# A change to a kernel

A Trainium2 kernel in Tile. Each change is traced through the code before it is run; then its result is given, and at the end why.

## The reference

~~~python
import math
import jax
import jax.numpy as jnp
from jax import lax
import numpy as np
D_MODEL = 2048
BATCH = 1
SEQ = 256
DEPTH = 2
N_MIXERS = 2
N_A_LAYERS = (DEPTH + 1) // 2
N_B_LAYERS = DEPTH // 2
EPS = 1e-6
NEG = -1e30
A_HEAD_DIM = 128
A_HEADS_PER_GROUP = 4
A_PATTERNS = ((128, 1), (512, 4), (2048, 16))
A_N_GROUPS = len(A_PATTERNS)
A_HEADS = A_HEADS_PER_GROUP * A_N_GROUPS
A_QKV_W = A_HEADS * A_HEAD_DIM
A_OUT_W = A_HEADS_PER_GROUP * A_HEAD_DIM
QBLK = 128
CHUNK = 128
B_GROUPS = 12
B_GROUP_W = 128
B_W = B_GROUPS * B_GROUP_W
MEM_LEN = 256
MEM_HEADS = 4
MEM_HEAD_DIM = 128
MEM_W = MEM_HEADS * MEM_HEAD_DIM
A_IN = 3 * A_QKV_W + MEM_W
A_OUT_IN = A_OUT_W + MEM_W
B_IN = 2 * B_W + MEM_W
B_OUT_IN = B_W + MEM_W
FF = 5632
CONV_W = 3
kernel_name = "hybrid_dilated_sgu_memory_encoder"
def rmsnorm(x, g):
    xf = x.astype(jnp.float32)
    y = xf * lax.rsqrt(jnp.mean(xf * xf, axis=-1, keepdims=True) + EPS)
    return (y * g.astype(jnp.float32)).astype(x.dtype)
def alibi_slopes():
    return (2.0 ** (-8.0 * (np.arange(A_HEADS) + 1) / A_HEADS)).astype(np.float32)
def dilated_window_attention(q, k, v, dilation, n_side, slopes):
    B, S, H, E = q.shape
    L = S // dilation
    nblk = -(-L // QBLK)
    Lp = nblk * QBLK
    W = QBLK + 2 * n_side
    qs = q.reshape(B, L, dilation, H, E)
    ks = k.reshape(B, L, dilation, H, E)
    vs = v.reshape(B, L, dilation, H, E)
    qb = jnp.pad(qs, ((0, 0), (0, Lp - L), (0, 0), (0, 0), (0, 0)))
    qb = qb.reshape(B, nblk, QBLK, dilation, H, E)
    pad_k = ((0, 0), (n_side, n_side + Lp - L), (0, 0), (0, 0), (0, 0))
    kp = jnp.pad(ks, pad_k)
    vp = jnp.pad(vs, pad_k)
    idx = np.arange(nblk)[:, None] * QBLK + np.arange(W)[None, :]
    kb = kp[:, idx]
    vb = vp[:, idx]
    s = jnp.einsum('bnqrhe,bnkrhe->bnrhqk', qb.astype(jnp.float32),
                   kb.astype(jnp.float32)) * (E ** -0.5)
    rel = np.arange(W)[None, :] - n_side - np.arange(QBLK)[:, None]
    band = np.abs(rel) <= n_side
    jk = np.arange(nblk)[:, None] * QBLK - n_side + np.arange(W)[None, :]
    valid = (jk >= 0) & (jk < L)
    mask = band[None, :, :] & valid[:, None, :]
    dist = (np.abs(rel) * dilation).astype(np.float32)
    alibi = -slopes[:, None, None] * dist[None]
    s = s + alibi[None, None, None]
    s = jnp.where(mask[None, :, None, None], s, NEG)
    lse = jax.nn.logsumexp(s, axis=-1)
    p = jnp.exp(s - lse[..., None])
    o = jnp.einsum('bnrhqk,bnkrhe->bnqrhe', p, vb.astype(jnp.float32))
    o = o.reshape(B, Lp, dilation, H, E)[:, :L].reshape(B, S, H, E)
    lse = lse.transpose(0, 1, 4, 2, 3).reshape(B, Lp, dilation, H)[:, :L].reshape(B, S, H)
    return o, lse
def mixer_a(proj):
    B, S, _ = proj.shape
    qkv = proj.reshape(B, S, 3, A_N_GROUPS, A_HEADS_PER_GROUP, A_HEAD_DIM)
    slopes_all = jnp.asarray(alibi_slopes())
    outs, lses = [], []
    for g, (window, dilation) in enumerate(A_PATTERNS):
        n_side = (window // 2) // dilation
        sl = slopes_all[g * A_HEADS_PER_GROUP:(g + 1) * A_HEADS_PER_GROUP]
        o, l = dilated_window_attention(qkv[:, :, 0, g], qkv[:, :, 1, g],
                                        qkv[:, :, 2, g], dilation, n_side, sl)
        outs.append(o)
        lses.append(l)
    outs = jnp.stack(outs)
    wts = jax.nn.softmax(jnp.stack(lses), axis=0)
    comb = jnp.sum(wts[..., None] * outs, axis=0)
    return comb.reshape(B, S, A_OUT_W).astype(proj.dtype)
def mixer_b(proj_uv, v_norm_g, w_s, s_bias):
    B, S, _ = proj_uv.shape
    uv = jax.nn.gelu(proj_uv, approximate=False)
    u, v = uv[..., :B_W], uv[..., B_W:]
    v = rmsnorm(v, v_norm_g)
    vc = v.reshape(B, S // CHUNK, CHUNK, B_GROUPS, B_GROUP_W)
    mixed = jnp.einsum('gpq,bcqge->bcpge', w_s, vc) + s_bias.T[None, None, :, :, None]
    return u * mixed.reshape(B, S, B_W)
def memory_cross_attention(qm, mem_n, w_kv):
    B, S, _ = qm.shape
    M = mem_n.shape[1]
    kv = jnp.einsum('bmd,df->bmf', mem_n, w_kv).reshape(B, M, 2, MEM_HEADS, MEM_HEAD_DIM)
    q = qm.reshape(B, S, MEM_HEADS, MEM_HEAD_DIM).astype(jnp.float32)
    k = kv[:, :, 0].astype(jnp.float32)
    v = kv[:, :, 1].astype(jnp.float32)
    s = jnp.einsum('bshe,bmhe->bhsm', q, k) * (MEM_HEAD_DIM ** -0.5)
    p = jax.nn.softmax(s, axis=-1)
    o = jnp.einsum('bhsm,bmhe->bshe', p, v)
    return o.reshape(B, S, MEM_W).astype(qm.dtype)
def conv_ffn(h, w_up, conv_w, conv_b, w_down):
    a = jnp.einsum('bsd,df->bsf', h, w_up)
    ap = jnp.pad(a, ((0, 0), (1, 1), (0, 0)))
    a = ap[:, :-2] * conv_w[0] + ap[:, 1:-1] * conv_w[1] + ap[:, 2:] * conv_w[2] + conv_b
    gate, val = a[..., :FF], a[..., FF:]
    return jnp.einsum('bsf,fd->bsd', jax.nn.gelu(gate, approximate=False) * val, w_down)
def setup_inputs(seed: int = 0) -> dict:
    key = jax.random.key(seed)
    ks = jax.random.split(key, 20)
    def nrm(k, shape, scale):
        return jax.random.normal(k, shape, jnp.float32) * scale
    D = D_MODEL
    return {
        "x": nrm(ks[0], (BATCH, SEQ, D), 1.0),
        "mem": nrm(ks[1], (BATCH, MEM_LEN, D), 1.0),
        "mix_norm_g": 1.0 + nrm(ks[2], (DEPTH, D), 0.02),
        "ffn_norm_g": 1.0 + nrm(ks[3], (DEPTH, D), 0.02),
        "mem_norm_g": 1.0 + nrm(ks[4], (DEPTH, D), 0.02),
        "w_mem_kv": nrm(ks[5], (DEPTH, D, 2 * MEM_W), D ** -0.5),
        "a_w_in": nrm(ks[6], (N_A_LAYERS, D, A_IN), D ** -0.5),
        "a_w_out": nrm(ks[7], (N_A_LAYERS, A_OUT_IN, D), A_OUT_IN ** -0.5),
        "b_w_in": nrm(ks[8], (N_B_LAYERS, D, B_IN), D ** -0.5),
        "b_v_norm_g": 1.0 + nrm(ks[9], (N_B_LAYERS, B_W), 0.02),
        "b_w_s": nrm(ks[10], (N_B_LAYERS, B_GROUPS, CHUNK, CHUNK), CHUNK ** -0.5),
        "b_s_bias": 1.0 + nrm(ks[11], (N_B_LAYERS, B_GROUPS, CHUNK), 0.02),
        "b_w_out": nrm(ks[12], (N_B_LAYERS, B_OUT_IN, D), B_OUT_IN ** -0.5),
        "ffn_w_up": nrm(ks[13], (DEPTH, D, 2 * FF), D ** -0.5),
        "ffn_conv_w": nrm(ks[14], (DEPTH, CONV_W, 2 * FF), CONV_W ** -0.5),
        "ffn_conv_b": nrm(ks[15], (DEPTH, 2 * FF), 0.02),
        "ffn_w_down": nrm(ks[16], (DEPTH, FF, D), FF ** -0.5),
        "final_norm_g": 1.0 + nrm(ks[17], (D,), 0.02),
    }
def reference(x, mem, mix_norm_g, ffn_norm_g, mem_norm_g, w_mem_kv, a_w_in, a_w_out,
              b_w_in, b_v_norm_g, b_w_s, b_s_bias, b_w_out, ffn_w_up, ffn_conv_w,
              ffn_conv_b, ffn_w_down, final_norm_g):
    for i in range(DEPTH):
        h = rmsnorm(x, mix_norm_g[i])
        mem_n = rmsnorm(mem, mem_norm_g[i])
        j = i // N_MIXERS
        if i % N_MIXERS == 0:
            proj = jnp.einsum('bsd,df->bsf', h, a_w_in[j])
            tok = mixer_a(proj[..., :3 * A_QKV_W])
            mem_out = memory_cross_attention(proj[..., 3 * A_QKV_W:], mem_n, w_mem_kv[i])
            w_out = a_w_out[j]
        else:
            proj = jnp.einsum('bsd,df->bsf', h, b_w_in[j])
            tok = mixer_b(proj[..., :2 * B_W], b_v_norm_g[j], b_w_s[j], b_s_bias[j])
            mem_out = memory_cross_attention(proj[..., 2 * B_W:], mem_n, w_mem_kv[i])
            w_out = b_w_out[j]
        cat = jnp.concatenate([tok, mem_out], axis=-1)
        x = x + jnp.einsum('bsf,fd->bsd', cat, w_out)
        h = rmsnorm(x, ffn_norm_g[i])
        x = x + conv_ffn(h, ffn_w_up[i], ffn_conv_w[i], ffn_conv_b[i], ffn_w_down[i])
    return rmsnorm(x, final_norm_g)
_drawn_inputs = setup_inputs
def setup_inputs(seed=0):
    import zlib
    import numpy as np
    out = dict(_drawn_inputs(seed))
    spreads = {}
    factors = {'mix_norm_g': 3.373,
     'mem_norm_g': 8.0,
     'b_v_norm_g': 27.246,
     'b_s_bias': 29.713,
     'final_norm_g': 7.958,
     'ffn_norm_g': 8.0,
     'ffn_conv_b': 8.0}
    for name, (base, spread) in spreads.items():
        noise = np.random.default_rng([zlib.crc32(name.encode()), seed]).standard_normal(out[name].shape)
        drawn = base * np.exp(spread * noise) if base else spread * noise
        out[name] = jnp.asarray(drawn.astype(out[name].dtype))
    for name, factor in factors.items():
        out[name] = (out[name] * factor).astype(out[name].dtype)
    return out
~~~

## The kernel

This version passes the check below.

~~~python
from contextlib import ExitStack
import concourse.bass as bass
import concourse.tile as tile
from concourse import mybir
from concourse._compat import with_exitstack
from concourse.masks import make_identity
F16 = mybir.dt.float16
F32 = mybir.dt.float32
I32 = mybir.dt.int32
AF = mybir.ActivationFunctionType
ALU = mybir.AluOpType
AX = mybir.AxisListType
P = 128
T = 256
D = 2048
KD = D // P
FF = 5632
FT = FF // P
KC = 4
FG = 512
EPS = 1e-6
NEG = -1e30
NH = 4
NG = 3
BG = 12
E_SCALE = 128 ** -0.5
SLOPES = [2.0 ** (-8.0 * (i + 1) / 12) for i in range(12)]
DILATION = (1, 4, 16)
SIDE = (64, 64, 64)
SW = 64.0
S_CAT = (1.0, 0.25)
S_ACT = 0.125
C_MIX, C_FFN, C_MEM, C_FIN, C_BV, C_CW, C_CB = 0, 32, 64, 96, 112, 124, 124 + 528
C_ALL = C_CB + 176
@with_exitstack
def trunk(ctx: ExitStack, tc: tile.TileContext, xT, memT, par, w, wsT, sbias, out):
    nc = tc.nc
    V, S, PE = nc.vector, nc.scalar, nc.tensor
    pool = ctx.enter_context(tc.tile_pool(name="pool", bufs=1))
    wraw = ctx.enter_context(tc.tile_pool(name="wraw", bufs=3))
    wsp = ctx.enter_context(tc.tile_pool(name="wsp", bufs=4))
    tmp = ctx.enter_context(tc.tile_pool(name="tmp", bufs=2))
    acc = ctx.enter_context(tc.tile_pool(name="acc", bufs=5, space=bass.MemoryType.PSUM))
    misc = ctx.enter_context(tc.tile_pool(name="misc", bufs=3, space=bass.MemoryType.PSUM))
    x = pool.tile([P, KD, T], F32, name="x")
    xs = pool.tile([P, KD, 2 * T], F16, name="xs")
    prm = pool.tile([P, C_ALL], F32, name="prm")
    cw = pool.tile([P, 528], F32, name="cw")
    ident = pool.tile([P, P], F32, name="ident")
    ones = pool.tile([P, P], F32, name="ones")
    km = [pool.tile([P, NH, T], F32, name=f"km{i}") for i in range(2)]
    vm = [pool.tile([P, 2, FG], F32, name=f"vm{i}") for i in range(2)]
    def block(name, g, c):
        raw = wraw.tile([P, KC, FG], F32, name="raw")
        nc.sync.dma_start(out=raw, in_=w[name][g, c])
        hi = wsp.tile([P, KC, FG], F16, name="whi")
        lo = wsp.tile([P, KC, FG], F16, name="wlo")
        S.activation(hi, raw, AF.Copy, scale=SW)
        V.scalar_tensor_tensor(lo, raw, SW, hi, op0=ALU.mult, op1=ALU.subtract)
        return hi, lo
    def project_t(name, g, act, nk, evac):
        ps = [acc.tile([P, 2 * T], F32, name="acc") for _ in range(4)]
        for c in range(nk // KC):
            hi, lo = block(name, g, c)
            for j in range(4):
                for k in range(KC):
                    kk = c * KC + k
                    f = slice(j * P, (j + 1) * P)
                    PE.matmul(ps[j], hi[:, k, f], act[:, kk, :], start=(kk == 0), stop=False)
                    PE.matmul(ps[j][:, T:], lo[:, k, f], act[:, kk, :T], start=False, stop=(kk == nk - 1))
        for j in range(4):
            evac(j, ps[j])
    def project_n(name, g, act, nk, evac):
        ps = [acc.tile([P, FG], F32, name="acc") for _ in range(2)]
        for c in range(nk // KC):
            hi, lo = block(name, g, c)
            for t in range(2):
                for k in range(KC):
                    kk = c * KC + k
                    ah = act[:, kk, t * P:(t + 1) * P]
                    al = act[:, kk, T + t * P:T + (t + 1) * P]
                    PE.matmul(ps[t], ah, hi[:, k, :], start=(kk == 0), stop=False)
                    PE.matmul(ps[t], ah, lo[:, k, :], start=False, stop=False)
                    PE.matmul(ps[t], al, hi[:, k, :], start=False, stop=(kk == nk - 1))
        for t in range(2):
            evac(t, ps[t])
    def join(dst, ps):
        b = tmp.tile([P, T], F32, name="jb")
        S.activation(b, ps[:, T:], AF.Copy)
        V.tensor_tensor(dst, ps[:, :T], b, op=ALU.add)
    def split(dst, src, scale):
        S.activation(dst[:, :, :T], src, AF.Copy, scale=scale)
        V.scalar_tensor_tensor(dst[:, :, T:], src, scale, dst[:, :, :T], op0=ALU.mult, op1=ALU.subtract)
    def rsqrt(dst, mean, n):
        s = tmp.tile([P, n], F32, name=f"rq_s{n}", bufs=1)
        q = tmp.tile([P, n], F32, name=f"rq_q{n}", bufs=1)
        S.activation(s, mean, AF.Sqrt)
        V.reciprocal(dst, s)
        V.tensor_tensor(q, dst, dst, op=ALU.mult)
        V.scalar_tensor_tensor(q, q, -0.5, mean, op0=ALU.mult, op1=ALU.mult)
        V.scalar_tensor_tensor(dst, q, 1.5, dst, op0=ALU.add, op1=ALU.mult)
    def square_part(src, c, part):
        sq = tmp.tile([P, KC, T], F32, name="h")
        S.activation(sq, src[:, c * KC:(c + 1) * KC, :], AF.Square)
        V.tensor_reduce(part[:, c, :], sq.rearrange("p k t -> p t k"), axis=AX.X, op=ALU.add)
    def rstd_of(part):
        ps = misc.tile([P, FG], F32, name="misc")
        for c in range(4):
            PE.matmul(ps[:, :T], ones, part[:, c, :], start=(c == 0), stop=(c == 3))
        mean = tmp.tile([P, T], F32, name="mean", bufs=1)
        V.tensor_scalar(mean, ps[:, :T], 1.0 / D, EPS, op0=ALU.mult, op1=ALU.add)
        r = tmp.tile([P, T], F32, name="rstd")
        rsqrt(r, mean, T)
        return r
    def norm_split(dst, src, part, col):
        r = rstd_of(part)
        for c in range(KD // KC):
            h = tmp.tile([P, KC, T], F32, name="h")
            for k in range(KC):
                kk = c * KC + k
                V.scalar_tensor_tensor(h[:, k, :], src[:, kk, :], prm[:, col + kk:col + kk + 1], r,
                                       op0=ALU.mult, op1=ALU.mult)
            split(dst[:, c * KC:(c + 1) * KC, :], h, 1.0)
    def new_part():
        return tmp.tile([P, 4, T], F32, name="part")
    def mem_kv(i, ms):
        def k_out(j, ps):
            join(km[i][:, j, :], ps)
        def v_out(t, ps):
            S.activation(vm[i][:, t, :], ps, AF.Copy, scale=1.0 / SW)
        project_t(f"kv{i}", 0, ms, KD, k_out)
        project_n(f"kv{i}", 1, ms, KD, v_out)
    def softmax(s, scale, n):
        m = tmp.tile([P, 1], F32, name="sm_m")
        l = tmp.tile([P, 1], F32, name="sm_l")
        r = tmp.tile([P, 1], F32, name="sm_r")
        f = s.rearrange("p n t -> p (n t)")
        V.tensor_reduce(m, f, axis=AX.X, op=ALU.max)
        V.tensor_scalar(m, m, -scale, None, op0=ALU.mult)
        S.activation(f, f, AF.Exp, bias=m, scale=scale, accum_out=l)
        V.reciprocal(r, l)
        V.tensor_scalar(f, f, r, None, op0=ALU.mult)
    def transpose_to(dst, s, n):
        for a in range(0, 2 * n, 4):
            b = min(a + 4, 2 * n)
            ps = misc.tile([P, FG], F32, name="misc")
            for j in range(a, b):
                PE.transpose(ps[:, (j - a) * P:(j - a + 1) * P], s[:, j // 2, (j % 2) * P:(j % 2 + 1) * P], ident)
            S.activation(dst[:, a:b, :], ps[:, :(b - a) * P].rearrange("p (j t) -> p j t", t=P), AF.Copy)
    def mem_attention(i, qm, cat, k0, scale):
        for h in range(NH):
            pT = tmp.tile([P, 2, 2, P], F32, name="mpT", bufs=1)
            for t in range(2):
                ps = misc.tile([P, FG], F32, name="misc")
                PE.matmul(ps[:, :T], qm[:, h, t * P:(t + 1) * P], km[i][:, h, :], start=True, stop=True)
                s = tmp.tile([P, 1, T], F32, name="ms")
                V.tensor_copy(s[:, 0, :], ps[:, :T])
                softmax(s, E_SCALE / (SW * SW), 1)
                transpose_to(pT[:, :, t, :], s, 1)
            ps = misc.tile([P, FG], F32, name="misc")
            for m in range(2):
                PE.matmul(ps[:, :T], vm[i][:, m, h * P:(h + 1) * P], pT[:, m].rearrange("p a t -> p (a t)"),
                          start=(m == 0), stop=(m == 1))
            split(cat[:, k0 + h:k0 + h + 1, :], ps[:, :T].unsqueeze(1), scale)
    def residual(name, act, nk, scale, part):
        def add_out(g):
            def f(j, ps):
                xx = x[:, g * 4 + j, :]
                V.scalar_tensor_tensor(xx, ps[:, :T], scale, xx, op0=ALU.mult, op1=ALU.add)
                V.scalar_tensor_tensor(xx, ps[:, T:], scale, xx, op0=ALU.mult, op1=ALU.add)
            return f
        for g in range(4):
            project_t(name, g, act, nk, add_out(g))
            square_part(x, g, part)
    def ffn(i, part):
        with tc.tile_pool(name=f"ffn{i}", bufs=1) as fp, tc.tile_pool(name=f"fft{i}", bufs=2) as ft:
            act = fp.tile([P, FT, 2 * T], F16, name="act")
            for g in range(FF // FG):
                gate = {}
                for half in range(2):
                    o = ft.tile([P, 4, T], F32, name=f"conv{half}")
                    gate[half] = o
                    def conv(j, ps, half=half, o=o, g=g):
                        a = ft.tile([P, T], F32, name="a")
                        join(a, ps)
                        f = half * FT + g * 4 + j
                        tap = [cw[:, i * 264 + q * 88 + f:i * 264 + q * 88 + f + 1] for q in range(3)]
                        cb = prm[:, C_CB + i * 88 + f:C_CB + i * 88 + f + 1]
                        S.activation(o[:, j, :], a, AF.Identity, bias=cb, scale=tap[1])
                        V.scalar_tensor_tensor(o[:, j, 1:], a[:, :T - 1], tap[0], o[:, j, 1:],
                                               op0=ALU.mult, op1=ALU.add)
                        V.scalar_tensor_tensor(o[:, j, :T - 1], a[:, 1:], tap[2], o[:, j, :T - 1],
                                               op0=ALU.mult, op1=ALU.add)
                    project_t(f"up{i}", 2 * g + half, xs, KD, conv)
                    if half == 0:
                        S.activation(o, o, AF.Gelu)
                V.tensor_tensor(gate[0], gate[0], gate[1], op=ALU.mult)
                split(act[:, g * 4:(g + 1) * 4, :], gate[0], S_ACT)
            residual(f"down{i}", act, FT, 1.0 / (SW * S_ACT), part)
    def mixer_a():
        with tc.tile_pool(name="ma", bufs=1) as mp, tc.tile_pool(name="mat", bufs=2) as mt:
            cat = mp.tile([P, 2 * NH, 2 * T], F16, name="cat")
            qm = mp.tile([P, NH, T], F32, name="qm")
            v = mp.tile([P, 2, NH * NG * P], F32, name="v")
            dist = mp.tile([P, 2, T], F32, name="dist")
            mask = mp.tile([P, 2, NG, T], F32, name="mask")
            with tc.tile_pool(name="mak", bufs=1) as mk:
                di = mk.tile([P, 2, T], I32, name="di")
                dj = mk.tile([P, 2, T], I32, name="dj")
                nc.gpsimd.iota(di, pattern=[[-P, 2], [1, T]], base=T, channel_multiplier=-1)
                V.tensor_copy(dist, di)
                V.tensor_scalar(dist, dist, float(-T), None, op0=ALU.add)
                S.activation(dist, dist, AF.Abs)
                for g in range(NG):
                    if DILATION[g] == 1:
                        V.tensor_scalar(mask[:, :, g, :], dist, float(SIDE[g]), NEG, op0=ALU.is_gt, op1=ALU.mult)
                    else:
                        V.tensor_scalar(dj, di, DILATION[g] - 1, None, op0=ALU.bitwise_and)
                        V.tensor_scalar(mask[:, :, g, :], dj, 0.0, NEG, op0=ALU.is_gt, op1=ALU.mult)
            def qm_out(j, ps):
                join(qm[:, j, :], ps)
            def v_out(g):
                def f(t, ps):
                    S.activation(v[:, t, g * FG:(g + 1) * FG], ps, AF.Copy, scale=1.0 / SW)
                return f
            project_t("ain", 0, xs, KD, qm_out)
            mem_attention(0, qm, cat, NH, S_CAT[0])
            for g in range(3):
                project_n("ain", 1 + g, xs, KD, v_out(g))
            qk = {}
            def qk_out(g):
                def f(j, ps):
                    n = g * 4 + j
                    h, r = divmod(n, 2 * NG)
                    if r == 0:
                        qk[h] = mt.tile([P, 2 * NG, T], F32, name="qk")
                    join(qk[h][:, r, :], ps)
                return f
            def head(h):
                bias = mt.tile([P, 2, NG, T], F32, name="bias", bufs=1)
                pT = mt.tile([P, 2 * NG, 2, P], F32, name="pT", bufs=1)
                for g in range(NG):
                    for t in range(2):
                        V.scalar_tensor_tensor(bias[:, t, g, :], dist[:, t, :], -SLOPES[g * NH + h], mask[:, t, g, :],
                                               op0=ALU.mult, op1=ALU.add)
                for t in range(2):
                    s = mt.tile([P, NG, T], F32, name="s")
                    for g in range(NG):
                        ps = misc.tile([P, FG], F32, name="misc")
                        PE.matmul(ps[:, :T], qk[h][:, g, t * P:(t + 1) * P], qk[h][:, NG + g, :], start=True, stop=True)
                        V.scalar_tensor_tensor(s[:, g, :], ps[:, :T], E_SCALE / (SW * SW), bias[:, t, g, :],
                                               op0=ALU.mult, op1=ALU.add)
                    softmax(s, 1.0, NG)
                    transpose_to(pT[:, :, t, :], s, NG)
                ps = misc.tile([P, FG], F32, name="misc")
                for j in range(2 * NG):
                    g, st = divmod(j, 2)
                    PE.matmul(ps[:, :T], v[:, st, (h * NG + g) * P:(h * NG + g + 1) * P],
                              pT[:, j].rearrange("p a t -> p (a t)"), start=(j == 0), stop=(j == 2 * NG - 1))
                split(cat[:, h:h + 1, :], ps[:, :T].unsqueeze(1), S_CAT[0])
            done = 0
            for g in range(6):
                project_t("ain", 4 + g, xs, KD, qk_out(g))
                while done < NH and (done + 1) * 2 * NG <= (g + 1) * 4:
                    head(done)
                    done += 1
            part = new_part()
            residual("aout", cat, 2 * NH, 1.0 / (SW * S_CAT[0]), part)
            return part
    def mixer_b():
        with tc.tile_pool(name="mb", bufs=1) as mp, tc.tile_pool(name="mbt", bufs=2) as mt:
            cat = mp.tile([P, BG + NH, 2 * T], F16, name="cat")
            qm = mp.tile([P, NH, T], F32, name="qm")
            v = mp.tile([P, 2, BG * P], F32, name="v")
            ws = mp.tile([P, BG, P], F32, name="ws")
            sb = mp.tile([P, BG, P], F32, name="sb")
            nc.sync.dma_start(out=ws, in_=wsT)
            nc.sync.dma_start(out=sb, in_=sbias)
            def qm_out(j, ps):
                join(qm[:, j, :], ps)
            def v_out(g):
                def f(t, ps):
                    S.activation(v[:, t, g * FG:(g + 1) * FG], ps, AF.Gelu, scale=1.0 / SW)
                return f
            project_t("bin", 0, xs, KD, qm_out)
            for g in range(3):
                project_n("bin", 1 + g, xs, KD, v_out(g))
            ss = mt.tile([P, 2], F32, name="ss")
            rs = mt.tile([P, 2], F32, name="rs")
            for t in range(2):
                sq = mt.tile([P, BG * P], F32, name="vsq", bufs=1)
                S.activation(sq, v[:, t, :], AF.Square, accum_out=ss[:, t:t + 1])
            V.tensor_scalar(ss, ss, 1.0 / (BG * P), EPS, op0=ALU.mult, op1=ALU.add)
            rsqrt(rs, ss, 2)
            for t in range(2):
                V.tensor_scalar(v[:, t, :], v[:, t, :], rs[:, t:t + 1], None, op0=ALU.mult)
            mem_attention(1, qm, cat, BG, S_CAT[1])
            for g in range(3):
                o = mt.tile([P, 4, T], F32, name="u")
                def u_out(j, ps, o=o, g=g):
                    f = g * 4 + j
                    a = mt.tile([P, T], F32, name="ua")
                    join(a, ps)
                    S.activation(o[:, j, :], a, AF.Gelu, scale=1.0 / SW)
                    pm = misc.tile([P, FG], F32, name="misc")
                    for c in range(2):
                        PE.matmul(pm[:, c * P:(c + 1) * P], v[:, c, f * P:(f + 1) * P], ws[:, f, :],
                                  start=True, stop=True)
                    mx = mt.tile([P, 2, P], F32, name="mx")
                    V.scalar_tensor_tensor(mx, pm[:, :T].rearrange("p (c t) -> p c t", c=2),
                                           prm[:, C_BV + f:C_BV + f + 1],
                                           sb[:, f:f + 1, :].to_broadcast([P, 2, P]), op0=ALU.mult, op1=ALU.add)
                    V.tensor_tensor(o[:, j, :], o[:, j, :], mx.rearrange("p c t -> p (c t)"), op=ALU.mult)
                project_t("bin", 4 + g, xs, KD, u_out)
                split(cat[:, g * 4:(g + 1) * 4, :], o, S_CAT[1])
            part = new_part()
            residual("bout", cat, BG + NH, 1.0 / (SW * S_CAT[1]), part)
            return part
    make_identity(nc, ident)
    V.memset(ones, 1.0)
    with tc.tile_pool(name="mem", bufs=1) as mpool:
        mraw = mpool.tile([P, KD, T], F32, name="mraw")
        ms = [mpool.tile([P, KD, 2 * T], F16, name=f"ms{i}") for i in range(2)]
        nc.sync.dma_start(out=prm, in_=par)
        for c in range(4):
            nc.sync.dma_start(out=mraw[:, c * 4:(c + 1) * 4, :], in_=memT[:, c * 4:(c + 1) * 4, :])
        part = new_part()
        for c in range(4):
            square_part(mraw, c, part)
        for c in range(4):
            nc.sync.dma_start(out=x[:, c * 4:(c + 1) * 4, :], in_=xT[:, c * 4:(c + 1) * 4, :])
        norm_split(ms[0], mraw, part, C_MEM)
        mem_kv(0, ms[0])
        xpart = new_part()
        for c in range(4):
            square_part(x, c, xpart)
        norm_split(xs, x, xpart, C_MIX)
        norm_split(ms[1], mraw, part, C_MEM + KD)
        V.tensor_scalar(cw, prm[:, C_CW:C_CW + 528], 1.0 / SW, None, op0=ALU.mult)
        mem_kv(1, ms[1])
    part = mixer_a()
    norm_split(xs, x, part, C_FFN)
    part = new_part()
    ffn(0, part)
    norm_split(xs, x, part, C_MIX + KD)
    part = mixer_b()
    norm_split(xs, x, part, C_FFN + KD)
    part = new_part()
    ffn(1, part)
    r = rstd_of(part)
    for c in range(4):
        o = tmp.tile([P, KC, T], F32, name="h")
        for k in range(KC):
            kk = c * KC + k
            V.scalar_tensor_tensor(o[:, k, :], x[:, kk, :], prm[:, C_FIN + kk:C_FIN + kk + 1], r,
                                   op0=ALU.mult, op1=ALU.mult)
        nc.sync.dma_start(out=out[:, c * 4:(c + 1) * 4, :], in_=o)
def kernel(**inputs):
    import numpy as np
    import concourse.bacc as bacc
    from concourse.bass_utils import run_bass_kernel_spmd as run
    a = {k: np.asarray(v) for k, v in inputs.items()}
    def blocks(m):
        k, f = m.shape
        return np.ascontiguousarray(m.reshape(k // FG, KC, P, f // FG, FG).transpose(3, 0, 2, 1, 4))
    def cols(v):
        return v.reshape(-1, P).T
    def rows_t(m):
        return np.ascontiguousarray(m.T.reshape(KD, P, T).transpose(1, 0, 2))
    def take(m, parts):
        return np.concatenate([m[:, s:e] for s, e in parts], axis=1)
    win = a["a_w_in"][0]
    hd = lambda which, g, h: (which * 1536 + (g * NH + h) * P, which * 1536 + (g * NH + h + 1) * P)
    order = [(4608, 5120)]
    order += [hd(2, g, h) for h in range(NH) for g in range(NG)]
    for h in range(NH):
        order += [hd(0, g, h) for g in range(NG)] + [hd(1, g, h) for g in range(NG)]
    arrays = {"w_ain": blocks(take(win, order))}
    arrays["w_bin"] = blocks(take(a["b_w_in"][0], [(3072, 3584), (1536, 3072), (0, 1536)]))
    arrays["w_aout"] = blocks(a["a_w_out"][0])
    arrays["w_bout"] = blocks(a["b_w_out"][0])
    up = [s for g in range(FF // FG) for s in ((g * FG, (g + 1) * FG), (FF + g * FG, FF + (g + 1) * FG))]
    for i in range(2):
        arrays[f"w_kv{i}"] = blocks(a["w_mem_kv"][i])
        arrays[f"w_up{i}"] = blocks(take(a["ffn_w_up"][i], up))
        arrays[f"w_down{i}"] = blocks(a["ffn_w_down"][i])
    arrays["xT"] = rows_t(a["x"][0])
    arrays["memT"] = rows_t(a["mem"][0])
    par = [cols(a[n][i]) for n in ("mix_norm_g", "ffn_norm_g", "mem_norm_g") for i in range(2)]
    par += [cols(a["final_norm_g"]), cols(a["b_v_norm_g"][0])]
    par += [cols(a["ffn_conv_w"][i][q]) for i in range(2) for q in range(3)]
    par += [cols(a["ffn_conv_b"][i]) for i in range(2)]
    arrays["par"] = np.ascontiguousarray(np.concatenate(par, axis=1))
    arrays["wsT"] = np.ascontiguousarray(a["b_w_s"][0].transpose(2, 0, 1))
    arrays["sbias"] = np.ascontiguousarray(np.broadcast_to(a["b_s_bias"][0][None], (P, BG, P)))
    nc = bacc.Bacc("TRN2", target_bir_lowering=False, num_devices=1)
    ap = {n: nc.dram_tensor(n, v.shape, mybir.dt.from_np(v.dtype), kind="ExternalInput").ap()
          for n, v in arrays.items()}
    out = nc.dram_tensor("outT", (P, KD, T), F32, kind="ExternalOutput").ap()
    with tile.TileContext(nc) as tc:
        trunk(tc, ap["xT"], ap["memT"], ap["par"], {n[2:]: v for n, v in ap.items() if n.startswith("w_")},
              ap["wsT"], ap["sbias"], out)
    r = run(nc, [arrays], core_ids=[0])
    o = r.results[0]["outT"]
    return np.ascontiguousarray(o.transpose(1, 0, 2).reshape(D, T).T)[None]
~~~

## The check

Each version is built for the chip and then run in the instruction-level simulator with its race detector on. The run must end, and the outputs must be finite and agree with the reference within bounds. A version can fail by a data race, a semaphore race, a deadlock, NaN or inf, wrong values, a read of memory that it has not written, or a refusal by the build. The simulator fills memory that was never written with NaN and refuses most reads of bytes that still belong to an earlier tile. Tile gives a tile its slot at its first write; tiles of one tag take their slots in the order in which the code first writes them, while other ready work may be reordered; a deadlock over slots is found when the kernel is built.

## Change 1, to the kernel above

~~~diff
--- before.py
+++ after.py
@@ -48,27 +48,32 @@
     cw = pool.tile([P, 528], F32, name="cw")
     ident = pool.tile([P, P], F32, name="ident")
     ones = pool.tile([P, P], F32, name="ones")
-    km = [pool.tile([P, NH, T], F32, name=f"km{i}") for i in range(2)]
-    vm = [pool.tile([P, 2, FG], F32, name=f"vm{i}") for i in range(2)]
-    def block(name, g, c):
-        raw = wraw.tile([P, KC, FG], F32, name="raw")
-        nc.sync.dma_start(out=raw, in_=w[name][g, c])
-        hi = wsp.tile([P, KC, FG], F16, name="whi")
-        lo = wsp.tile([P, KC, FG], F16, name="wlo")
+    ms = pool.tile([P, KD, 2 * T], F16, name="ms")
+    km = pool.tile([P, NH, T], F32, name="km")
+    vm = pool.tile([P, 2, FG], F32, name="vm")
+    qm = pool.tile([P, NH, T], F32, name="qm")
+    def block(name, g, c, kc=KC):
+        raw = wraw.tile([P, KC * FG], F32, name="raw")
+        nc.sync.dma_start(out=raw, in_=w[name][g, c].rearrange("p k f -> p (k f)"))
+        hi = wsp.tile([P, KC * FG], F16, name="whi")
+        lo = wsp.tile([P, KC * FG], F16, name="wlo")
         S.activation(hi, raw, AF.Copy, scale=SW)
         V.scalar_tensor_tensor(lo, raw, SW, hi, op0=ALU.mult, op1=ALU.subtract)
-        return hi, lo
-    def project_t(name, g, act, nk, evac):
-        ps = [acc.tile([P, 2 * T], F32, name="acc") for _ in range(4)]
-        for c in range(nk // KC):
-            hi, lo = block(name, g, c)
-            for j in range(4):
-                for k in range(KC):
-                    kk = c * KC + k
-                    f = slice(j * P, (j + 1) * P)
+        return hi.rearrange("p (k f) -> p k f", k=kc), lo.rearrange("p (k f) -> p k f", k=kc)
+    def project_t(name, g, act, nk, evac, kc=KC):
+        nj = KC * FG // kc // P
+        ps = [acc.tile([P, 2 * T], F32, name="acc") for _ in range(nj)]
+        for c in range(nk // kc):
+            hi, lo = block(name, g, c, kc)
+            for j in range(nj):
+                f = slice(j * P, (j + 1) * P)
+                for k in range(kc):
+                    kk = c * kc + k
                     PE.matmul(ps[j], hi[:, k, f], act[:, kk, :], start=(kk == 0), stop=False)
+                for k in range(kc):
+                    kk = c * kc + k
                     PE.matmul(ps[j][:, T:], lo[:, k, f], act[:, kk, :T], start=False, stop=(kk == nk - 1))
-        for j in range(4):
+        for j in range(nj):
             evac(j, ps[j])
     def project_n(name, g, act, nk, evac):
         ps = [acc.tile([P, FG], F32, name="acc") for _ in range(2)]
@@ -99,37 +104,48 @@
         V.tensor_tensor(q, dst, dst, op=ALU.mult)
         V.scalar_tensor_tensor(q, q, -0.5, mean, op0=ALU.mult, op1=ALU.mult)
         V.scalar_tensor_tensor(dst, q, 1.5, dst, op0=ALU.add, op1=ALU.mult)
-    def square_part(src, c, part):
-        sq = tmp.tile([P, KC, T], F32, name="h")
-        S.activation(sq, src[:, c * KC:(c + 1) * KC, :], AF.Square)
-        V.tensor_reduce(part[:, c, :], sq.rearrange("p k t -> p t k"), axis=AX.X, op=ALU.add)
-    def rstd_of(part):
+    class Squares:
+        def __init__(self):
+            self.part = tmp.tile([P, T], F32, name="part")
+            self.last = tmp.tile([P, T], F32, name="sqlast", bufs=1)
+        def add(self, k, src):
+            if k == 0:
+                S.activation(self.part, src, AF.Square)
+            elif k == KD - 1:
+                S.activation(self.last, src, AF.Square)
+            else:
+                sq = tmp.tile([P, T], F32, name="sq")
+                S.activation(sq, src, AF.Square)
+                V.tensor_tensor(self.part, self.part, sq, op=ALU.add)
+        def rstd(self, r_tok):
+            ps = misc.tile([P, FG], F32, name="misc")
+            for t in range(2):
+                for i, sq in enumerate((self.part, self.last)):
+                    PE.matmul(ps[:, t:t + 1], sq[:, t * P:(t + 1) * P], ones[:, :1], start=(i == 0), stop=(i == 1))
+            mean = tmp.tile([P, 2], F32, name="mean")
+            V.tensor_scalar(mean, ps[:, :2], 1.0 / D, EPS, op0=ALU.mult, op1=ALU.add)
+            rsqrt(r_tok, mean, 2)
+    def over_partitions(r_tok):
+        dg = tmp.tile([P, 2, P], F32, name="dg", bufs=1)
+        V.tensor_scalar(dg[:, 0, :], ident, r_tok[:, 0:1], None, op0=ALU.mult)
+        S.activation(dg[:, 1, :], ident, AF.Copy, scale=r_tok[:, 1:2])
         ps = misc.tile([P, FG], F32, name="misc")
-        for c in range(4):
-            PE.matmul(ps[:, :T], ones, part[:, c, :], start=(c == 0), stop=(c == 3))
-        mean = tmp.tile([P, T], F32, name="mean", bufs=1)
-        V.tensor_scalar(mean, ps[:, :T], 1.0 / D, EPS, op0=ALU.mult, op1=ALU.add)
-        r = tmp.tile([P, T], F32, name="rstd")
-        rsqrt(r, mean, T)
-        return r
-    def norm_split(dst, src, part, col):
-        r = rstd_of(part)
-        for c in range(KD // KC):
-            h = tmp.tile([P, KC, T], F32, name="h")
-            for k in range(KC):
-                kk = c * KC + k
-                V.scalar_tensor_tensor(h[:, k, :], src[:, kk, :], prm[:, col + kk:col + kk + 1], r,
-                                       op0=ALU.mult, op1=ALU.mult)
-            split(dst[:, c * KC:(c + 1) * KC, :], h, 1.0)
-    def new_part():
-        return tmp.tile([P, 4, T], F32, name="part")
-    def mem_kv(i, ms):
-        def k_out(j, ps):
-            join(km[i][:, j, :], ps)
-        def v_out(t, ps):
-            S.activation(vm[i][:, t, :], ps, AF.Copy, scale=1.0 / SW)
-        project_t(f"kv{i}", 0, ms, KD, k_out)
-        project_n(f"kv{i}", 1, ms, KD, v_out)
+        PE.matmul(ps[:, :T], ones, dg.rearrange("p a t -> p (a t)"), start=True, stop=True)
+        return ps[:, :T]
+    def norm_split(dst, src, col, squares=None, r_tok=None):
+        if r_tok is None:
+            r_tok = tmp.tile([P, 2], F32, name="r_tok")
+        if squares is not None:
+            squares.rstd(r_tok)
+        r = over_partitions(r_tok)
+        for k in range(KD):
+            h = tmp.tile([P, T], F32, name="h")
+            V.scalar_tensor_tensor(h, src[:, k, :], prm[:, col + k:col + k + 1], r, op0=ALU.mult, op1=ALU.mult)
+            split(dst[:, k:k + 1, :], h.unsqueeze(1), 1.0)
+    def k_out(j, ps):
+        join(km[:, j, :], ps)
+    def v_out(t, ps):
+        S.activation(vm[:, t, :], ps, AF.Copy, scale=1.0 / SW)
     def softmax(s, scale, n):
         m = tmp.tile([P, 1], F32, name="sm_m")
         l = tmp.tile([P, 1], F32, name="sm_l")
@@ -147,32 +163,32 @@
             for j in range(a, b):
                 PE.transpose(ps[:, (j - a) * P:(j - a + 1) * P], s[:, j // 2, (j % 2) * P:(j % 2 + 1) * P], ident)
             S.activation(dst[:, a:b, :], ps[:, :(b - a) * P].rearrange("p (j t) -> p j t", t=P), AF.Copy)
-    def mem_attention(i, qm, cat, k0, scale):
+    def mem_attention(cat, k0, scale):
         for h in range(NH):
             pT = tmp.tile([P, 2, 2, P], F32, name="mpT", bufs=1)
             for t in range(2):
                 ps = misc.tile([P, FG], F32, name="misc")
-                PE.matmul(ps[:, :T], qm[:, h, t * P:(t + 1) * P], km[i][:, h, :], start=True, stop=True)
+                PE.matmul(ps[:, :T], qm[:, h, t * P:(t + 1) * P], km[:, h, :], start=True, stop=True)
                 s = tmp.tile([P, 1, T], F32, name="ms")
                 V.tensor_copy(s[:, 0, :], ps[:, :T])
                 softmax(s, E_SCALE / (SW * SW), 1)
                 transpose_to(pT[:, :, t, :], s, 1)
             ps = misc.tile([P, FG], F32, name="misc")
             for m in range(2):
-                PE.matmul(ps[:, :T], vm[i][:, m, h * P:(h + 1) * P], pT[:, m].rearrange("p a t -> p (a t)"),
+                PE.matmul(ps[:, :T], vm[:, m, h * P:(h + 1) * P], pT[:, m].rearrange("p a t -> p (a t)"),
                           start=(m == 0), stop=(m == 1))
             split(cat[:, k0 + h:k0 + h + 1, :], ps[:, :T].unsqueeze(1), scale)
-    def residual(name, act, nk, scale, part):
+    def residual(name, act, nk, scale, squares):
         def add_out(g):
             def f(j, ps):
                 xx = x[:, g * 4 + j, :]
                 V.scalar_tensor_tensor(xx, ps[:, :T], scale, xx, op0=ALU.mult, op1=ALU.add)
                 V.scalar_tensor_tensor(xx, ps[:, T:], scale, xx, op0=ALU.mult, op1=ALU.add)
+                squares.add(g * 4 + j, xx)
             return f
         for g in range(4):
             project_t(name, g, act, nk, add_out(g))
-            square_part(x, g, part)
-    def ffn(i, part):
+    def ffn(i, squares):
         with tc.tile_pool(name=f"ffn{i}", bufs=1) as fp, tc.tile_pool(name=f"fft{i}", bufs=2) as ft:
             act = fp.tile([P, FT, 2 * T], F16, name="act")
             for g in range(FF // FG):
@@ -196,11 +212,10 @@
                         S.activation(o, o, AF.Gelu)
                 V.tensor_tensor(gate[0], gate[0], gate[1], op=ALU.mult)
                 split(act[:, g * 4:(g + 1) * 4, :], gate[0], S_ACT)
-            residual(f"down{i}", act, FT, 1.0 / (SW * S_ACT), part)
+            residual(f"down{i}", act, FT, 1.0 / (SW * S_ACT), squares)
     def mixer_a():
         with tc.tile_pool(name="ma", bufs=1) as mp, tc.tile_pool(name="mat", bufs=2) as mt:
             cat = mp.tile([P, 2 * NH, 2 * T], F16, name="cat")
-            qm = mp.tile([P, NH, T], F32, name="qm")
             v = mp.tile([P, 2, NH * NG * P], F32, name="v")
             dist = mp.tile([P, 2, T], F32, name="dist")
             mask = mp.tile([P, 2, NG, T], F32, name="mask")
@@ -217,14 +232,11 @@
                     else:
                         V.tensor_scalar(dj, di, DILATION[g] - 1, None, op0=ALU.bitwise_and)
                         V.tensor_scalar(mask[:, :, g, :], dj, 0.0, NEG, op0=ALU.is_gt, op1=ALU.mult)
-            def qm_out(j, ps):
-                join(qm[:, j, :], ps)
             def v_out(g):
                 def f(t, ps):
                     S.activation(v[:, t, g * FG:(g + 1) * FG], ps, AF.Copy, scale=1.0 / SW)
                 return f
-            project_t("ain", 0, xs, KD, qm_out)
-            mem_attention(0, qm, cat, NH, S_CAT[0])
+            mem_attention(cat, 0, S_CAT[0])
             for g in range(3):
                 project_n("ain", 1 + g, xs, KD, v_out(g))
             qk = {}
@@ -257,27 +269,25 @@
                     g, st = divmod(j, 2)
                     PE.matmul(ps[:, :T], v[:, st, (h * NG + g) * P:(h * NG + g + 1) * P],
                               pT[:, j].rearrange("p a t -> p (a t)"), start=(j == 0), stop=(j == 2 * NG - 1))
-                split(cat[:, h:h + 1, :], ps[:, :T].unsqueeze(1), S_CAT[0])
+                split(cat[:, NH + h:NH + h + 1, :], ps[:, :T].unsqueeze(1), S_CAT[0])
             done = 0
             for g in range(6):
                 project_t("ain", 4 + g, xs, KD, qk_out(g))
                 while done < NH and (done + 1) * 2 * NG <= (g + 1) * 4:
                     head(done)
                     done += 1
-            part = new_part()
-            residual("aout", cat, 2 * NH, 1.0 / (SW * S_CAT[0]), part)
-            return part
+            project_t("kvk", 0, ms, KD, k_out, kc=8)
+            squares = Squares()
+            residual("aout", cat, 2 * NH, 1.0 / (SW * S_CAT[0]), squares)
+            return squares
     def mixer_b():
         with tc.tile_pool(name="mb", bufs=1) as mp, tc.tile_pool(name="mbt", bufs=2) as mt:
             cat = mp.tile([P, BG + NH, 2 * T], F16, name="cat")
-            qm = mp.tile([P, NH, T], F32, name="qm")
             v = mp.tile([P, 2, BG * P], F32, name="v")
             ws = mp.tile([P, BG, P], F32, name="ws")
             sb = mp.tile([P, BG, P], F32, name="sb")
             nc.sync.dma_start(out=ws, in_=wsT)
             nc.sync.dma_start(out=sb, in_=sbias)
-            def qm_out(j, ps):
-                join(qm[:, j, :], ps)
             def v_out(g):
                 def f(t, ps):
                     S.activation(v[:, t, g * FG:(g + 1) * FG], ps, AF.Gelu, scale=1.0 / SW)
@@ -294,7 +304,7 @@
             rsqrt(rs, ss, 2)
             for t in range(2):
                 V.tensor_scalar(v[:, t, :], v[:, t, :], rs[:, t:t + 1], None, op0=ALU.mult)
-            mem_attention(1, qm, cat, BG, S_CAT[1])
+            mem_attention(cat, BG, S_CAT[1])
             for g in range(3):
                 o = mt.tile([P, 4, T], F32, name="u")
                 def u_out(j, ps, o=o, g=g):
@@ -313,43 +323,50 @@
                     V.tensor_tensor(o[:, j, :], o[:, j, :], mx.rearrange("p c t -> p (c t)"), op=ALU.mult)
                 project_t("bin", 4 + g, xs, KD, u_out)
                 split(cat[:, g * 4:(g + 1) * 4, :], o, S_CAT[1])
-            part = new_part()
-            residual("bout", cat, BG + NH, 1.0 / (SW * S_CAT[1]), part)
-            return part
+            squares = Squares()
+            residual("bout", cat, BG + NH, 1.0 / (SW * S_CAT[1]), squares)
+            return squares
     make_identity(nc, ident)
     V.memset(ones, 1.0)
+    def qm_out(j, ps):
+        join(qm[:, j, :], ps)
     with tc.tile_pool(name="mem", bufs=1) as mpool:
         mraw = mpool.tile([P, KD, T], F32, name="mraw")
-        ms = [mpool.tile([P, KD, 2 * T], F16, name=f"ms{i}") for i in range(2)]
-        nc.sync.dma_start(out=prm, in_=par)
+        rm = mpool.tile([P, 2], F32, name="rm")
         for c in range(4):
             nc.sync.dma_start(out=mraw[:, c * 4:(c + 1) * 4, :], in_=memT[:, c * 4:(c + 1) * 4, :])
-        part = new_part()
-        for c in range(4):
-            square_part(mraw, c, part)
+        nc.scalar.dma_start(out=prm, in_=par)
+        squares = Squares()
+        for k in range(KD):
+            squares.add(k, mraw[:, k, :])
+        norm_split(ms, mraw, C_MEM, squares, rm)
+        project_t("kv0", 0, ms, KD, k_out)
         for c in range(4):
             nc.sync.dma_start(out=x[:, c * 4:(c + 1) * 4, :], in_=xT[:, c * 4:(c + 1) * 4, :])
-        norm_split(ms[0], mraw, part, C_MEM)
-        mem_kv(0, ms[0])
-        xpart = new_part()
-        for c in range(4):
-            square_part(x, c, xpart)
-        norm_split(xs, x, xpart, C_MIX)
-        norm_split(ms[1], mraw, part, C_MEM + KD)
+        squares = Squares()
+        for k in range(KD):
+            squares.add(k, x[:, k, :])
+        norm_split(xs, x, C_MIX, squares)
+        project_n("kv0", 1, ms, KD, v_out)
+        project_t("ain", 0, xs, KD, qm_out)
         V.tensor_scalar(cw, prm[:, C_CW:C_CW + 528], 1.0 / SW, None, op0=ALU.mult)
-        mem_kv(1, ms[1])
-    part = mixer_a()
-    norm_split(xs, x, part, C_FFN)
-    part = new_part()
-    ffn(0, part)
-    norm_split(xs, x, part, C_MIX + KD)
-    part = mixer_b()
-    norm_split(xs, x, part, C_FFN + KD)
-    part = new_part()
-    ffn(1, part)
-    r = rstd_of(part)
+        norm_split(ms, mraw, C_MEM + KD, None, rm)
+    squares = mixer_a()
+    norm_split(xs, x, C_FFN, squares)
+    project_t("kvk", 1, ms, KD, lambda j, ps: k_out(2 + j, ps), kc=8)
+    squares = Squares()
+    ffn(0, squares)
+    norm_split(xs, x, C_MIX + KD, squares)
+    project_n("kvv", 0, ms, KD, v_out)
+    squares = mixer_b()
+    norm_split(xs, x, C_FFN + KD, squares)
+    squares = Squares()
+    ffn(1, squares)
+    r_tok = tmp.tile([P, 2], F32, name="r_tok")
+    squares.rstd(r_tok)
+    r = over_partitions(r_tok)
     for c in range(4):
-        o = tmp.tile([P, KC, T], F32, name="h")
+        o = tmp.tile([P, KC, T], F32, name="o")
         for k in range(KC):
             kk = c * KC + k
             V.scalar_tensor_tensor(o[:, k, :], x[:, kk, :], prm[:, C_FIN + kk:C_FIN + kk + 1], r,
@@ -360,9 +377,10 @@
     import concourse.bacc as bacc
     from concourse.bass_utils import run_bass_kernel_spmd as run
     a = {k: np.asarray(v) for k, v in inputs.items()}
-    def blocks(m):
+    def blocks(m, kc=KC):
         k, f = m.shape
-        return np.ascontiguousarray(m.reshape(k // FG, KC, P, f // FG, FG).transpose(3, 0, 2, 1, 4))
+        fw = KC * FG // kc
+        return np.ascontiguousarray(m.reshape(k // (kc * P), kc, P, f // fw, fw).transpose(3, 0, 2, 1, 4))
     def cols(v):
         return v.reshape(-1, P).T
     def rows_t(m):
@@ -380,8 +398,10 @@
     arrays["w_aout"] = blocks(a["a_w_out"][0])
     arrays["w_bout"] = blocks(a["b_w_out"][0])
     up = [s for g in range(FF // FG) for s in ((g * FG, (g + 1) * FG), (FF + g * FG, FF + (g + 1) * FG))]
+    arrays["w_kv0"] = blocks(a["w_mem_kv"][0])
+    arrays["w_kvk"] = blocks(a["w_mem_kv"][1][:, :FG], kc=8)
+    arrays["w_kvv"] = blocks(a["w_mem_kv"][1][:, FG:])
     for i in range(2):
-        arrays[f"w_kv{i}"] = blocks(a["w_mem_kv"][i])
         arrays[f"w_up{i}"] = blocks(take(a["ffn_w_up"][i], up))
         arrays[f"w_down{i}"] = blocks(a["ffn_w_down"][i])
     arrays["xT"] = rows_t(a["x"][0])
~~~

### Trace

1. The hunks in order.
 - Pool: `ms`, `km`, `vm` and `qm` become single persistent tiles.
 - `block` loads flat [P, 2048] tiles and returns views by `kc`. `project_t` takes `kc`, and all hi matmuls of a chunk precede its lo matmuls.
 - `square_part` and `rstd_of` become `Squares` (tags `part`, `sqlast`, `sq`, `mean`) and `over_partitions` (tag `dg`, one misc bank).
 - `norm_split` works one k at a time (tag `h`, now [P, T]). `mem_kv` is gone.
 - `mem_attention` loses `i` and `qm`. In `mixer_a` it writes cat from 0, and `head` writes `cat[:, NH + h...]`.
 - The `kvk` and `kvv` projections are spread over the body. `prm` loads on the scalar queue. The last tile takes tag `o`.
 - Host: `blocks(m, kc)`, and arrays `w_kv0`, `w_kvk`, `w_kvv`.

2. `blocks` with kc=8: `fw` = 4*512/8 = 256. For m [2048, 512] the reshape is (2, 8, 128, 2, 256) and the transpose gives (g=2, c=2, 128, 8, 256). On the device, `w[name][g, c].rearrange("p k f -> p (k f)")` has 2048 elements, the width of `raw`. In `project_t`, nj = 2048//8//128 = 2 and c runs over 0 and 1. kk = 0 at first, 7 and 8 at the middle, 15 at the end, with f up to 256. The shapes agree. With kc=4, fw is 512 as before.

3. Does the hi-then-lo order disturb accumulation? For c=0 and k=0, hi with `start` covers all 512 columns of the bank. The Trainium skill's PSUM page says `first_mm` clears the bits of the bank, and later matmuls add where the bit is set. The first lo matmul follows four hi matmuls, so columns T: already have their bits. The final `stop` is the lo matmul at kk = nk - 1. Each sum holds the same terms as before.

4. Who writes `km` before each read? Layer 0 gets j=0..3 from `project_t("kv0", 0, ...)`. `mem_attention(cat, 0, ...)` reads them at the start of `mixer_a`. After the heads, `kvk` g=0 overwrites j=0,1; after `mixer_a`, g=1 passes `2 + j`, giving 2 and 3. `vm` is rewritten by `project_n("kvv", 0, ...)` before `mixer_b`. That call resolves to the trunk's `v_out`, since the mixers' own `v_out` are local. `qm` is written from ain block 0 before `mixer_a`, and in `mixer_b` by the kept `project_t("bin", 0, ...)` with the trunk's `qm_out`, bound before the call. Tile tracks these overwrites.

5. `ms`: layer 0's version is read by kv0 blocks 0 and 1, both written before `norm_split(ms, mraw, C_MEM + KD, None, rm)`. `rm` was filled by `squares.rstd(r_tok)` in the first call, and `mraw` is still inside its pool. The second version therefore has valid sources, and `kvk` and `kvv` read it later.

6. `Squares`: k=0 writes `part`, k=1..14 add through `sq`, and k=15 writes `last`. `rstd` computes sq.T @ ones[:, :1], an output [128, 1] at column t, accumulating `part` then `last`. The start for t=1 clears bits in the same bank, but t=0's group is finished and its data stays, so both sums hold. All 16 squares are counted once, and in `residual`, g*4+j reaches 0..15 in order after both adds to `xx`. `sqlast` has one slot: the earlier object's last reader is its `rstd`, issued before the next object's k=15 write every time. No cycle arises.

7. `over_partitions`: dg[:, 0, n] is r_tok[n, 0] on the diagonal, and ones.T @ dg copies it to every partition, columns 0..255. `scalar_tensor_tensor` then has one PSUM input and one SBUF input, legal under the rule of at most one PSUM tensor. Copy takes `scale` as a [P, 1] pointer, which the ScalarE page allows. The misc bank is held through the 16 trips while nothing inside asks for another.

8. Space is near the limit, so bytes are added.
 - pool: 16384*3 + 3328 + 2112 + 1024 + 3*4096 = 67904.
 - wraw 24576 and wsp 32768 bring it to 125248.
 - tmp: jb 2048, part 2048, sqlast 1024, sq 2048, dg 1024, h 2048, mpT 2048, ms 2048, o 8192, small ones 384: 22912. Sum 148160.
 - FFN: act 45056, conv 16384, a 2048: 63488. Sum 211648.
 - `mixer_a` with `mak` open: 28672 + 30720 + 4096 = 63488, the same sum.
 - About 208 KiB, or about 212,800 bytes, can be used, so about 1,200 bytes remain. It fits, narrowly.

9. Now the order of cat in `mixer_a`. `mem_attention(cat, 0, S_CAT[0])` writes blocks k0 + h = 0, 1, 2, 3 with the memory output. `split(cat[:, NH + h:NH + h + 1, :], ...)` writes blocks 4..7 with the token output. Before, these were 4..7 and 0..3. Does the weight follow? `residual("aout", cat, 2 * NH, ...)` multiplies `act[:, kk, :]` by rows kk*128.. of `w_aout`, with kk = c*4 + k. The host line is `arrays["w_aout"] = blocks(a["a_w_out"][0])`, context in the diff, with no row permutation. In `blocks`, row r goes to c = r//512, k = (r//128)%4, partition r%128, so block kk holds rows kk*128 on.

10. The reference has `cat = jnp.concatenate([tok, mem_out], axis=-1)`, so rows 0..511 of `a_w_out` belong to tok. On the device, kk=0 multiplies memory head 0 by tok head 0's rows, kk=3 memory head 3 by tok head 3's rows, and kk=7 tok head 3 by memory head 3's rows. All eight blocks are mismatched. Could another step undo it? `add_out` touches only output columns, and `S_CAT[0]` is common to both. Nothing restores the pairing.

11. Size: the memory norm gain is scaled by 8, so the memory values are several times x's unit scale, and the rows of `a_w_out` are independent draws. The added term is an unrelated vector of comparable or larger size than x. It enters the residual stream and passes into the FFN, layer 1 and the final norm. This is far beyond rounding.

12. `mixer_b` keeps tok at 0..11 and memory at `BG`, matching `b_w_out`. The `prm` load on another queue is waited on by its readers through Tile.

13. Weighing: space and the single slots close, and no ordering fault was found. The swapped halves of cat against unpermuted `w_aout` apply on every schedule. All values stay finite, so the forecast is that the run ends and the comparison fails. The small remaining doubt lies with the narrow space.

Verdict before the run: it gives wrong values (chance of passing: 3 in 100).

### Result

The version gave wrong values.

~~~text
output 0 (1, 256, 2048): relative error 1.306e+00 (under 2e-2 is asked for); farthest at (0, 62, 1680): 30.145347595214844 for -21.19108772277832
~~~

## Trying a fix

Steps 9 and 10 found it: `cat` holds memory before tok, but `w_aout` keeps tok's rows first, giving the 1.306e+00 error and 30.145347595214844 for -21.19108772277832. Rolling the host rows by `NH * P` restores the pairing and keeps the new order; restoring the device indices would undo it.

~~~diff
--- before.py
+++ after.py
@@ -396,5 +396,5 @@
     arrays = {"w_ain": blocks(take(win, order))}
     arrays["w_bin"] = blocks(take(a["b_w_in"][0], [(3072, 3584), (1536, 3072), (0, 1536)]))
-    arrays["w_aout"] = blocks(a["a_w_out"][0])
+    arrays["w_aout"] = blocks(np.roll(a["a_w_out"][0], NH * P, axis=0))
     arrays["w_bout"] = blocks(a["b_w_out"][0])
     up = [s for g in range(FF // FG) for s in ((g * FG, (g + 1) * FG), (FF + g * FG, FF + (g + 1) * FG))]
~~~

The array has 1024 rows. A roll by 512 puts rows 512..1023, the memory rows, at blocks 0..3 and the tok rows at 4..7, as in `cat`. `w_bout` already matches. Shapes, tiles and device instructions stay as in the run that ended, so no new space or ordering risk arises. What remains is a second value error that the first hid, for instance in the `kvk` blocks, whose indices agree on a recount. Chance of passing: 95 in 100.

The patched version passed the check.

The pass confirms the cause: with only the row order of `w_aout` changed, the outputs agree with the reference. Of the remaining error it says only that it is within the bound asked for, and the patched version was not run on a chip. The patch cures the fault and gives up nothing of the change: the memory heads keep blocks 0 to 3 of `cat`. `w_bout` needs no such roll, since `mixer_b` keeps the tokens first.

## Why change 1 failed

The row order of a weight must equal the block order of the activation it contracts with. The rule comes from the code: `project_t` pairs `act[:, kk, :]` with block kk by index alone. Before the change, `cat` held tokens, then memory, as the reference does, so the unpermuted array fitted. The fault is arithmetic in the program and its host arrays, so a chip would compute the same wrong product. Not run there.

The trace in hindsight. The forecast was right, by the true cause. Steps 9 and 10 decided it, setting the new `cat` indices against the unpermuted `w_aout`. Step 1 says that "all hi matmuls of a chunk precede its lo matmuls"; the code orders them so only within each `j`, and the lo matmuls of one `j` come before the hi matmuls of the next. Each `j` has its own PSUM tile, so no sum is affected. Step 3 says "The first lo matmul follows four hi matmuls"; that holds for kc=4, but in the `kvk` calls kc=8 puts eight before it. Its conclusion stands, because `start` falls on the first of them in either case. The sums of step 8 recount to 211648 of about 212,800 bytes, leaving about 1,200. Step 11 estimated the size from the input scales without computing it; the comparison in the result settles it. That the run reached a comparison settles the doubt over space. The patched version keeps every other change, so no second fault is shown in them.

To carry over. When a change reorders the blocks of a concatenated activation, check that the host packing of the weight contracted with it permutes its rows the same way, block by block against the reference's concatenation.
